# A change to a kernel

A Trainium2 kernel in Tile. Each change is traced through the code before it is run; then its result is given, and at the end why.

## The inputs

From the reference program:

~~~python
D_MODEL = 1024
BATCH = 1
SEQ = 1024
DEPTH = 1
ATT_HEADS = 4
ATT_HEAD_DIM = 64
ATT_Q_WIDTH = ATT_HEADS * 2 * ATT_HEAD_DIM
ATT_V_DIM = 2 * ATT_HEAD_DIM
ATT_V_WIDTH = ATT_HEADS * ATT_V_DIM
ROPE_THETA = 10000.0
Q_BLOCK = 128
SUBLN_EPS = 1e-5
CONV_WIDTH = D_MODEL // 2
CONV_K = 3
N_BRANCHES = 2
IN_SIZES = (ATT_Q_WIDTH, ATT_Q_WIDTH, ATT_V_WIDTH, CONV_WIDTH, CONV_WIDTH, CONV_WIDTH, N_BRANCHES * D_MODEL)
IN_COLS = sum(IN_SIZES)
N_GROUPS = 4
EXPERTS_PER_GROUP = 8
N_EXPERTS = N_GROUPS * EXPERTS_PER_GROUP
TOP_K = 2
EXPERT_FF = D_MODEL // 2
MOE_BLOCK = 128
LN_EPS = 1e-5
DEEPNORM_ALPHA = (2.0 * DEPTH) ** 0.25
DEEPNORM_BETA = (8.0 * DEPTH) ** -0.25
kernel_name = "hybrid_diffattn_shortconv_hmoe_deepnorm"
~~~

The reference program's inputs, by name, type and shape:

~~~text
x: float32 [1, 1024, 1024]
positions: int32 [1, 1024]
w_in: float32 [1, 1024, 5120]
b_gate: float32 [1, 2048]
lambda_q1: float32 [1, 64]
lambda_k1: float32 [1, 64]
lambda_q2: float32 [1, 64]
lambda_k2: float32 [1, 64]
subln_g: float32 [1, 128]
w_o_att: float32 [1, 512, 1024]
conv_w: float32 [1, 3, 512]
w_o_conv: float32 [1, 512, 1024]
w_mix_out: float32 [1, 1024, 1024]
ln1_g: float32 [1, 1024]
ln1_b: float32 [1, 1024]
w_router_group: float32 [1, 1024, 4]
b_router_group: float32 [1, 4]
w_router_expert: float32 [1, 1024, 32]
b_router_expert: float32 [1, 32]
w_exp_gate: float32 [1, 32, 1024, 512]
w_exp_up: float32 [1, 32, 1024, 512]
w_exp_down: float32 [1, 32, 512, 1024]
ln2_g: float32 [1, 1024]
ln2_b: float32 [1, 1024]
~~~

## The kernel

This version passes the check below. Parts that the changes do not touch are left out, as marked.

~~~python
import math
from contextlib import ExitStack
import numpy as np
import concourse.bass as bass
import concourse.tile as tile
from concourse import mybir
from concourse.bass_types import dram_disjoint_views
from concourse.masks import make_identity
from concourse._compat import with_exitstack
F32 = mybir.dt.float32
F32R = mybir.dt.float32r
BF16 = mybir.dt.bfloat16
# ... lines 13 to 16 left out
AX = mybir.AxisListType
PSUM = bass.MemoryType.PSUM
DRAM = bass.MemoryType.DRAM
P = 128
S = 1024
D = 1024
NT = S // P
KD = D // P
DW = D + 2
HEADS = 4
ALPHA = 2.0 ** 0.25
# ... lines 28 to 30 left out
MAGIC = 1.5 * 2.0 ** 23
# ... lines 32 to 35 left out
N_EXP = 32
NR = 40
LIMITS = (32.0, 64.0, 128.0, 160.0, 192.0)
LOT = 16
LOTS = 13
LOT_BITS = 4
# ... lines 42 to 46 left out
SLOT = list(range(RAW_BUFS))
# ... lines 48 to 64 left out
def constants(K):
    nc, tc = K.nc, K.tc
    G, V = nc.gpsimd, nc.vector
    const = K.const
    K.ident = const.tile([P, P], F32, name="ident")
    make_identity(nc, K.ident)
    K.cols = const.tile([P, 48], F32, name="cols")
    K.lam = const.tile([P, 2], F32, name="lam")
    K.epss = const.tile([P, 1], F32, name="epss")
    K.epsc = const.tile([P, 1], F32, name="epsc")
    G.memset(K.epsc, EPS)
    K.one1 = const.tile([P, 1], F32, name="one1")
    K.maskb = const.tile([P, P], BF16, name="maskb")
    K.identb = const.tile([P, P], BF16, name="identb")
    V.tensor_copy(K.identb, K.ident)
    K.ssq = const.tile([P, HEADS, NT], F32, name="ssq")
    K.L = const.tile([P, NT, 40], F32, name="L")
    K.gm = const.tile([P, NT, 8], F32, name="gm")
    K.em = const.tile([P, NT, 8], F32, name="em")
    K.aw = const.tile([P, NT, 2], F32, name="aw")
    K.second = const.tile([P, 256], F32, name="second")
    K.gidx = const.tile([P, 256], I32, name="gidx")
    K.sidx = const.tile([P, 256], I32, name="sidx")
    K.cmax = const.tile([P, 1], I32, name="cmax")
    K.cnt = const.tile([P, 32], I32, name="cnt")
    K.kind = const.tile([P, 32], I32, name="kind")
    dram = K.dram
    K.h_dram = dram.tile([S, DW], F32, name="h_dram")
    K.y_dram = dram.tile([2 * S, D], F32, name="y_dram")
    K.y_views = dram_disjoint_views(K.y_dram, 2 * N_EXP)
    K.g_dram = dram.tile([P, 16, S], F32, name="g_dram")
    K.z_dram = dram.tile([P, 4, S], F32, name="z_dram")
def small_inputs(K, tab, ps):
    nc = K.nc
    V, A, G, T, SY = nc.vector, nc.scalar, nc.gpsimd, nc.tensor, nc.sync
# ... lines 100 to 117 left out
    V.reduce_sum(lsum, lprod, axis=AX.X)
# ... lines 119 to 131 left out
    G.affine_select(mf, mf, pattern=[[-1, P]], compare_op=ALU.is_ge, fill=-3.0e38, base=0, channel_multiplier=1)
# ... lines 133 to 159 left out
def first_part(K, stL, stR):
    nc, tc = K.nc, K.tc
    V, A, G, T, SY = nc.vector, nc.scalar, nc.gpsimd, nc.tensor, nc.sync
# ... lines 163 to 167 left out
    K.qp = K.stM.enter_context(tc.tile_pool(name="qp", bufs=2, side="left", reuse_waits="tile"))
# ... lines 169 to 173 left out
    qkv = sr.enter_context(tc.tile_pool(name="qkv", bufs=1, side="right"))
    ks = [qkv.tile([P, 4, 512], F32, name=f"ks{g}") for g in range(2)]
    vs = qkv.tile([P, NT, 512], F32, name="vs")
    w1 = sr.enter_context(tc.tile_pool(name="w1", bufs=2, side="right"))
    s2 = ExitStack()
    w2 = s2.enter_context(tc.tile_pool(name="w2", bufs=2, side="right"))
    def piece(pool, src, k):
        raw = pool.tile([P, D], F32, name="wr")
        hi = pool.tile([P, D], F32R, name="wh")
        lo = pool.tile([P, D], F32R, name="wl")
        SY.dma_start(raw.rearrange("p (k f) -> p k f", k=k), src.rearrange("(k p) f -> p k f", p=P))
        split(hi, lo, raw)
        return hi.rearrange("p (k f) -> p k f", k=k), lo.rearrange("p (k f) -> p k f", k=k)
    with ExitStack() as st:
        tab = st.enter_context(tc.tile_pool(name="tab", bufs=1, side="right"))
        tmp = st.enter_context(tc.tile_pool(name="tmpB", bufs=2, side="right"))
# ... lines 190 to 194 left out
        def load_x(tb):
            xr = tmp.tile([P, D], F32, name="xr", bufs=3)
            SY.dma_start(xr, x2[tb * P:(tb + 1) * P, :])
            for kg in range(2):
                ps = pst.tile([P, 4, P], F32, name="ps")
                for k in range(4):
                    kk = kg * 4 + k
                    T.transpose(ps[:, k], xr[:, kk * P:(kk + 1) * P], ident)
# ... lines 203 to 206 left out
        pv = pst.tile([P, 4, P], F32, name="ps")
        qt, kt = small_inputs(K, tab, pv.rearrange("p a b -> p (a b)"))
        def rope(dst, ps, tabs, tb, v0):
# ... lines 210 to 212 left out
            sb = sn[:, tb][:, None, :].to_broadcast([P, 4, 32])
            u = tmp.tile([P, 2, 4, 32], F32, name="ropeu")
            V.tensor_mul(o.rearrange("p v (a d) -> p v a d", a=2), t.rearrange("p v (a d) -> p v a d", a=2),
                         ct[:, tb][:, None, None, :].to_broadcast([P, 4, 2, 32]))
            V.tensor_mul(u[:, 0], t[:, :, 32:64], sb)
            V.tensor_mul(u[:, 1], t[:, :, 0:32], sb)
            G.tensor_sub(o[:, :, 0:32], o[:, :, 0:32], u[:, 0])
            G.tensor_add(o[:, :, 32:64], o[:, :, 32:64], u[:, 1])
        for c in range(6):
# ... lines 222 to 224 left out
            for tb in range(NT):
# ... lines 226 to 228 left out
                ts = slice(tb * P, (tb + 1) * P)
                for k in range(KD):
                    T.matmul(ps, xh[:, k, ts], wh[k], start=k == 0, stop=False)
                    T.matmul(ps, xh[:, k, ts], wl[k], start=False, stop=False)
                    T.matmul(ps, xl[:, k, ts], wh[k], start=False, stop=k == KD - 1)
                if c < 2:
                    rope(qs, ps, qt, tb, (c % 2) * 4)
                elif c < 4:
                    rope(ks, ps, kt, tb, (c % 2) * 4)
                else:
                    A.copy(vs[:, tb, (c % 2) * 256:(c % 2) * 256 + 256], ps)
    def load_cols(pool, c0):
        return piece(pool, w_in2[:, c0:c0 + P], KD)
    def proj_T(ps, w, half):
        hi, lo = w
        hs = slice(half * 512, half * 512 + 512)
        for k in range(KD):
            T.matmul(ps, hi[:, k], xh[:, k, hs], start=k == 0, stop=False)
            T.matmul(ps, hi[:, k], xl[:, k, hs], start=False, stop=False)
            T.matmul(ps, lo[:, k], xh[:, k, hs], start=False, stop=k == KD - 1)
    cols = K.cols
    with ExitStack() as st:
        cv = st.enter_context(tc.tile_pool(name="cv", bufs=2, side="right", reuse_waits="tile"))
        pc = st.enter_context(tc.tile_pool(name="pc", bufs=5, space=PSUM, reuse_waits="tile"))
        n = 0
        for c in range(4):
# ... lines 255 to 259 left out
            u = cv.tile([P, S + 2], F32, name="u")
            G.memset(u[:, 0:2], 0.0)
            y = cv.tile([P, S], F32, name="y")
            for half in range(2):
                hs = slice(half * 512, half * 512 + 512)
                pcc = pc.tile([P, 512], F32, name="pc")
                proj_T(pcc, wcc, half)
                A.copy(y[:, hs], pcc)
            for half in range(2):
                hs = slice(half * 512, half * 512 + 512)
                pcx = pc.tile([P, 512], F32, name="pc")
                proj_T(pcx, wcx, half)
                V.tensor_mul(u[:, 2 + half * 512:514 + half * 512], y[:, hs], pcx)
            for half in range(2):
                hs = slice(half * 512, half * 512 + 512)
                b = half * 512
                V.tensor_scalar_mul(y[:, hs], u[:, b:b + 512], cols[:, c:c + 1])
                for j in (1, 2):
                    V.scalar_tensor_tensor(y[:, hs], u[:, b + j:b + j + 512], cols[:, j * 4 + c:j * 4 + c + 1],
                                           y[:, hs], op0=ALU.mult, op1=ALU.add)
                pcb = pc.tile([P, 512], F32, name="pc")
                proj_T(pcb, wcb, half)
                V.tensor_mul(y[:, hs], y[:, hs], pcb)
            SY.dma_start(K.z_dram[:, c], y)
    s2.close()
    K.psg = K.stP.enter_context(tc.tile_pool(name="psg", bufs=2, space=PSUM, reuse_waits="tile"))
    K.ps1 = K.stP.enter_context(tc.tile_pool(name="ps1", bufs=1, space=PSUM, reuse_waits="tile"))
# ... lines 287 to 289 left out
    kq = sr.enter_context(tc.tile_pool(name="kq", bufs=2, side="right", reuse_waits="tile"))
    pp = sr.enter_context(tc.tile_pool(name="pp", bufs=2, side="right", reuse_waits="tile"))
    sm = sr.enter_context(tc.tile_pool(name="sm", bufs=4, side="right", reuse_waits="tile"))
    LO, HI = slice(0, 64), slice(64, 128)
    def prep(h):
        kh = [kq.tile([P, S], F32R, name=f"kh{m}") for m in range(2)]
        kl = kq.tile([P, S], F32R, name="kl")
        qh = [kq.tile([P, S], F32R, name=f"qh{m}") for m in range(2)]
        for src, is_k in ((ks, True), (qs, False)):
            for g in range(2):
                gs = slice(g * 512, g * 512 + 512)
                ps = ps1.tile([P, 512], F32, name="tp")
                for b in range(4):
                    T.transpose(ps[:, b * P:(b + 1) * P], src[g][:, b, h * P:(h + 1) * P], ident)
                for m, (a, b) in enumerate(((LO, HI), (HI, LO))):
                    if is_k:
                        A.copy(kh[m][a, gs], ps[a])
                        V.tensor_sub(kl[a, gs], ps[a], kh[m][a, gs].bitcast(F32))
                        G.tensor_copy(kh[m][b, gs], kh[m][a, gs].bitcast(F32))
                    else:
                        A.copy(qh[m][a, gs], ps[a])
                        V.tensor_sub(qh[m][b, gs], ps[a], qh[m][a, gs].bitcast(F32))
        return [(kh[m], kl[a], qh[m], a) for m, a in enumerate((LO, HI))]
    def scores(maps, i):
# ... lines 314 to 316 left out
        for m in range(2):
            kh, kl, qh, a = maps[m]
            ps = psc.tile([P, S], F32, name="sc")
            for c in range(0, kw, 512):
                n = max(256, min(512, kw - c))
                q = qh[:, i * P:(i + 1) * P]
                T.matmul(ps[:, c:c + n], q, kh[:, c:c + n], start=True, stop=False)
                if c + 512 >= kw:
                    T.matmul(ps[:, i * P:kw], K.identb, K.maskb, start=False, stop=False, skip_group_check=True)
                T.matmul(ps[:, c:c + n], q[a], kl[:, c:c + n], start=False, stop=True)
            nm = sm.tile([P, 1], F32, name="nm")
            V.tensor_reduce(nm, ps[:, 0:kw], axis=AX.X, op=ALU.max, negate=True)
            p = pp.tile([P, S], F32, name=f"p{m}")
            A.activation(p[:, 0:kw], ps[:, 0:kw], AF.Exp, bias=nm, scale=1.0, accum_out=s[:, m:m + 1])
            res.append(p)
        return res, s
    def values(h, i, res, s):
# ... lines 334 to 336 left out
        V.reciprocal(r, s)
        V.tensor_mul(r, r, K.lam)
        A.activation(p0[:, 0:kw], p0[:, 0:kw], AF.Copy, scale=r[:, 0:1])
        V.scalar_tensor_tensor(p0[:, 0:kw], p1[:, 0:kw], r[:, 1:2], p0[:, 0:kw], op0=ALU.mult, op1=ALU.add)
        ct = pp.tile([P, S], F32, name="ct", bufs=1)
        po = ps1.tile([P, 512], F32, name="po")[:, 0:P]
        for g in range(0, i + 1, 4):
            nb = min(4, i + 1 - g)
            ps = ps1.tile([P, 512], F32, name="tp")
            for b in range(nb):
                T.transpose(ps[:, b * P:(b + 1) * P], p0[:, (g + b) * P:(g + b + 1) * P], ident)
            V.tensor_copy(ct[:, g * P:(g + nb) * P], ps[:, 0:nb * P])
            for b in range(nb):
                kb = g + b
                T.matmul(po, ct[:, kb * P:(kb + 1) * P], vs[:, kb, h * P:(h + 1) * P], start=kb == 0, stop=kb == i)
        A.copy(qs[i // 4][:, i % 4, h * P:(h + 1) * P], po)
        junk = kq.tile([P, P], F32, name="junk", bufs=1)
        A.activation(junk, po, AF.Square, accum_out=K.ssq[:, h, i:i + 1])
    def order(h):
        return range(NT) if h + 1 < HEADS else range(NT - 1, -1, -1)
    def head_scale(hs):
        A.activation(K.ssq[:, hs], K.ssq[:, hs], AF.Sqrt, bias=K.epss, scale=1.0 / P)
        V.reciprocal(K.ssq[:, hs], K.ssq[:, hs])
        for h in range(hs.start, hs.stop):
            for g in range(2):
                o = qs[g][:, :, h * P:(h + 1) * P]
                (G if h + 1 < HEADS else V).tensor_mul(o, o, K.ssq[:, h, g * 4:g * 4 + 4][:, :, None]
                                                       .to_broadcast([P, 4, P]))
    gw = {}
    def gates(n):
# ... lines 367 to 369 left out
        ps = psg.tile([P, 512], F32, name="psg")
        proj_T(ps, gw["w"], half)
        t = pp.tile([P, 512], F32, name="gt")
        A.activation(t, ps, AF.Tanh, bias=cols[:, 12 + c:13 + c], scale=0.5)
        SY.dma_start(K.g_dram[:, c, half * 512:half * 512 + 512], t)
# ... lines 375 to 377 left out
    for h in range(HEADS):
        for i in order(h):
            cur = scores(maps, i)
            for _ in range(2 if n < 8 else 1):
# ... lines 382 to 387 left out
            if pend is not None:
# ... lines 389 to 394 left out
    head_scale(slice(0, HEADS - 1))
    values(*pend)
    K.head_scale = head_scale
    K.conv0 = [psg.tile([P, 512], F32, name="psg") for _ in range(2)]
# ... lines 399 to 401 left out
def open_proj(K, stL, w1, piece):
    nc, tc = K.nc, K.tc
    K.mgA = K.stM.enter_context(tc.tile_pool(name="mgA", bufs=4, side="left", reuse_waits="tile"))
    K.m = [K.mgA.tile([P, 2, KD, P], F32R, name="m") for _ in range(4)]
    K.stZ = ExitStack()
    zp = K.stZ.enter_context(tc.tile_pool(name="zp", bufs=1, side="left", reuse_waits="tile"))
    K.zh = zp.tile([P, 4, S], F32R, name="zh")
    K.zl = zp.tile([P, 4, S], F32R, name="zl")
    for c in range(4):
        t = w1.tile([P, S], F32, name="wr")
# ... lines 412 to 414 left out
    K.wo_first = [(hi[:, :, 0:P], lo[:, :, 0:P])]
def out_T(K, ps, w, ah, al):
    hi, lo = w
    for k in range(4):
        for a, wt in ((ah, hi), (al, hi), (ah, lo)):
            for half in range(2):
                hs = slice(half * 512, half * 512 + 512)
                K.nc.tensor.matmul(ps[half], wt[:, k], a[:, k, hs], start=k == 0 and wt is hi and a is ah,
                                   stop=k == 3 and wt is lo)
def projections(K, stR):
    nc, tc = K.nc, K.tc
    V, A, G, T, SY = nc.vector, nc.scalar, nc.gpsimd, nc.tensor, nc.sync
    ident, cols = K.ident, K.cols
    K.tp = K.stZ.enter_context(tc.tile_pool(name="tpD", bufs=4, side="left", reuse_waits="tile"))
    K.wo = K.stZ.enter_context(tc.tile_pool(name="wo", bufs=1, side="left", reuse_waits="tile"))
    K.mgB = K.stM.enter_context(tc.tile_pool(name="mgB", bufs=4, side="right", reuse_waits="tile"))
    K.m += [K.mgB.tile([P, 2, KD, P], F32R, name="m") for _ in range(4)]
    K.wm0 = stR.enter_context(tc.tile_pool(name="wm0", bufs=1, side="right", reuse_waits="tile"))
    with ExitStack() as st:
        op = st.enter_context(tc.tile_pool(name="op", bufs=1, side="right", reuse_waits="tile"))
        oh = op.tile([P, 4, S], F32R, name="oh")
        ol = op.tile([P, 4, S], F32R, name="ol")
# ... lines 437 to 439 left out
        def pair():
            turn[0] += 1
            if turn[0] % 3 == 0:
                return [K.psg.tile([P, 512], F32, name="psg") for _ in range(2)]
            pa = pya.tile([P, S], F32, name="pa")
            return [pa[:, 0:512], pa[:, 512:1024]]
        def load_wo(w, d):
            raw = wo.tile([P, 4, P], F32, name="wor", bufs=2)
            SY.dma_start(raw, w[0][:, d * P:(d + 1) * P].rearrange("(k p) f -> p k f", p=P))
            hi = wo.tile([P, 4, P], F32R, name="woh", bufs=3)
            lo = wo.tile([P, 4, P], F32R, name="wol", bufs=3)
            split_into(nc, hi, lo, raw)
            return hi, lo
        def conv(d):
            t1 = K.tp.tile([P, S], F32, name="t")
            SY.dma_start(t1, K.g_dram[:, 8 + d])
            ps = K.conv0
            if d > 0:
                w = load_wo(K.w_o_conv, d)
                ps = pair()
                out_T(K, ps, w, K.zh, K.zl)
            for half in range(2):
                hs = slice(half * 512, half * 512 + 512)
                V.scalar_tensor_tensor(t1[:, hs], t1[:, hs], 1.0, ps[half], op0=ALU.add, op1=ALU.mult)
            return t1
        def att(d, t1):
            w = load_wo(K.w_o_att, d)
            t0 = K.tp.tile([P, S], F32, name="t")
            SY.dma_start(t0, K.g_dram[:, d])
            pa = pair()
            out_T(K, pa, w, oh, ol)
            for half in range(2):
                hs = slice(half * 512, half * 512 + 512)
                V.scalar_tensor_tensor(t0[:, hs], t0[:, hs], 1.0, pa[half], op0=ALU.add, op1=ALU.mult)
            V.tensor_add(t0, t0, t1)
            for tb in range(NT):
                ts = slice(tb * P, (tb + 1) * P)
                m = K.m[tb]
                A.activation(m[:, 0, d], t0[:, ts], AF.Copy, scale=0.5)
                V.scalar_tensor_tensor(m[:, 1, d], t0[:, ts], 0.5, m[:, 0, d].bitcast(F32), op0=ALU.mult,
                                       op1=ALU.subtract)
        for h in range(HEADS):
            if h == HEADS - 1:
                K.head_scale(slice(h, h + 1))
            for g in range(2):
                gs = slice(g * 512, g * 512 + 512)
                ps = K.ps1.tile([P, 512], F32, name=("tp", "po")[g])
                for b in range(4):
                    T.transpose(ps[:, b * P:(b + 1) * P], K.qs[g][:, b, h * P:(h + 1) * P], ident)
                A.activation(oh[:, h, gs], ps, AF.Copy, scale=cols[:, 28:29])
                V.scalar_tensor_tensor(ol[:, h, gs], ps, cols[:, 28:29], oh[:, h, gs].bitcast(F32),
                                       op0=ALU.mult, op1=ALU.subtract)
        t1 = conv(0)
        for d in range(8):
            nxt = conv(d + 1) if d + 1 < 8 else None
            att(d, t1)
            t1 = nxt
    K.stZ.close()
def mixing(K, stL, stR):
    nc, tc = K.nc, K.tc
    V, A, G, T, SY = nc.vector, nc.scalar, nc.gpsimd, nc.tensor, nc.sync
    ident = K.ident
    rp = stR.enter_context(tc.tile_pool(name="rp", bufs=1, side="right", reuse_waits="tile"))
    st = ExitStack()
    pm = st.enter_context(tc.tile_pool(name="pm", bufs=2, space=PSUM, reuse_waits="tile"))
    rps = st.enter_context(tc.tile_pool(name="rps", bufs=1, space=PSUM, reuse_waits="tile"))
    wm1 = stR.enter_context(tc.tile_pool(name="wm1", bufs=1, side="right", reuse_waits="tile"))
    wm = []
    for k in range(KD):
        raw = K.wm0.tile([P, D], F32, name="wmr", bufs=2)
        SY.dma_start(raw, K.w_mix[0][k * P:(k + 1) * P, :])
        pool = K.wm0 if k < 2 else wm1
        hi = pool.tile([P, D], F32R, name=f"wmh{k}")
        lo = pool.tile([P, D], F32R, name=f"wml{k}")
        split_into(nc, hi, lo, raw)
        wm.append((hi, lo))
    lg = rp.tile([P, D], F32, name="lg")
    SY.dma_start(lg, K.ln1_g.to_broadcast([P, D]))
    lb = rp.tile([P, D], F32, name="lb")
    SY.dma_start(lb, K.ln1_b.to_broadcast([P, D]))
    wr = rp.tile([P, KD, NR], F32, name="wr")
    G.memset(wr, 0.0)
    SY.dma_start(wr[:, :, 0:4], K.w_rg[0].rearrange("(k p) c -> p k c", p=P))
    SY.dma_start(wr[:, :, 8:40], K.w_re[0].rearrange("(k p) c -> p k c", p=P))
    rb = rp.tile([P, 40], F32, name="rb")
    G.memset(rb, -3.0e38)
    SY.dma_start(rb[:, 0:4], K.b_rg.to_broadcast([P, 4]))
    SY.dma_start(rb[:, 8:40], K.b_re.to_broadcast([P, 32]))
    pb = rps.tile([P, P], F32, name="pl")
    for k in range(KD):
        bb = rp.tile([P, P], F32, name="bb", bufs=2)
        V.tensor_copy(bb, K.cols[:, 40 + k:41 + k].to_broadcast([P, P]))
        T.matmul(pb[:, 0:NR], bb, wr[:, k], start=k == 0, stop=k == KD - 1)
    V.tensor_add(rb, rb, pb[:, 0:40])
    V.tensor_mul(wr[:, :, 0:40], wr[:, :, 0:40], K.cols[:, 32:40][:, :, None].to_broadcast([P, KD, 40]))
    io = rp.tile([P, P], F32, name="io")
# ... lines 536 to 543 stand in the diff
    ids = rp.tile([P, NT, 2], F32, name="ids")
    G.iota(ids, pattern=[[P, NT], [S, 2]], base=-4095, channel_multiplier=1, allow_small_or_imprecise_dtypes=True)
    trf = rp.tile([P, P], F32, name="trf")
    G.memset(trf, 1.0)
    G.affine_select(trf, trf, pattern=[[1, P]], compare_op=ALU.is_gt, fill=0.0, base=0, channel_multiplier=-1)
    tri = rp.tile([P, P], BF16, name="tri")
    V.tensor_copy(tri, trf)
    one = rp.tile([P, P], BF16, name="one")
    G.memset(one, 1.0)
    acc = rp.tile([P, 32], BF16, name="acc")
    G.memset(acc, 0.0)
    tab2 = rps.tile([P, 256], F32, name="tabp")
    def product(tbs):
        pss = [pm.tile([P, D], F32, name="pm") for _ in tbs]
        for k in range(KD):
            hi, lo = wm[k]
            for tb, ps in zip(tbs, pss):
                mh, ml = K.m[tb][:, 0], K.m[tb][:, 1]
                for i, (a, w) in enumerate(((mh, hi), (mh, lo), (ml, hi))):
                    for half in range(2):
                        hs = slice(half * 512, half * 512 + 512)
                        T.matmul(ps[:, hs], a[:, k], w[:, hs], start=k == 0 and i == 0,
                                 stop=k == KD - 1 and i == 2)
        return pss
    def norm(tb, ps):
        ts = slice(tb * P, (tb + 1) * P)
        xr = rp.tile([P, D], F32, name="xr", bufs=2)
# ... lines 571 to 590 stand in the diff
        A.activation(xr, r, AF.Square, accum_out=mu[:, 2:3])
        A.activation(mu[:, 3:4], mu[:, 2:3], AF.Sqrt, bias=K.epsc, scale=1.0 / D)
        V.reciprocal(mu[:, 3:4], mu[:, 3:4])
# ... lines 594 to 604 stand in the diff
        V.scalar_tensor_tensor(L, pl[:, 0:40], rstd, rb, op0=ALU.mult, op1=ALU.add)
# ... lines 606 to 611 stand in the diff
        V.tensor_mul(sel, L[:, 8:40].rearrange("p (g e) -> p g e", g=4), oh[:, :, None].to_broadcast([P, 4, 8]))
        es = t([8], F32, "es")
        V.reduce_sum(es, sel.rearrange("p g e -> p e g"), axis=AX.X)
# ... lines 615 to 620 stand in the diff
        V.tensor_tensor(E, io[:, 0:32][:, None, :].to_broadcast([P, 2, 32]),
                        ef[:, :, None].to_broadcast([P, 2, 32]), op=ALU.is_equal)
        sb = t([32], BF16, "sb")
        V.tensor_add(sb, E[:, 0], E[:, 1])
# ... lines 625 to 654 stand in the diff
        load_raw(K, len(K.RAW) - 1)
# ... lines 656 to 707 stand in the diff
        s = (K.w_eg[0], K.w_eu[0])[j % 2][e, (j // 2) * 512:(j // 2) * 512 + 512]
    else:
        s = K.w_ed[0][e, (j - 4) * 256:(j - 3) * 256]
    return s.rearrange("(k p) f -> p k f", p=P)
def piece_view(t, p):
    return t.rearrange("p (k f) -> p k f", k=4 if p % 6 < 4 else 2)
def load_raw(K, p):
    K.nc.sync.dma_start(piece_view(K.RAW[SLOT[p]][:, 0:2048], p), src_piece(K, ORDER[p // 6], p % 6))
def load_next(K, p):
    if p in NEXT:
        load_raw(K, NEXT[p])
def experts(K):
    nc, tc = K.nc, K.tc
    V, A, G, T, SY = nc.vector, nc.scalar, nc.gpsimd, nc.tensor, nc.sync
    ident = K.ident
    h_dram, y_dram = K.h_dram, K.y_dram
    gidx, sidx, cnt = K.gidx, K.sidx, K.cnt
    E = N_EXP
    NP = 6 * E
    view = piece_view
    def split(hi, lo, raw):
        split_into(nc, hi, lo, raw)
    def gcol(e, b=0):
        return gidx[:, b * E + ORDER[e]:b * E + ORDER[e] + 1]
    def scol(e, b=0):
        return sidx[:, b * E + ORDER[e]:b * E + ORDER[e] + 1]
    def weight(w, xs, second):
        V.scalar_tensor_tensor(w, xs[:, D + 1:DW], second, xs[:, D:D + 1], op0=ALU.mult, op1=ALU.add)
    def wcol(e, b=0):
        w = ep.tile([P, 1], F32, name=f"w{b}")
        weight(w, (XS, XS2)[b][e % X_BUFS], K.second[:, b * E + ORDER[e]:b * E + ORDER[e] + 1])
        return w
    def gather(xs, gi):
        G.indirect_dma_start(out=xs, out_offset=None, in_=h_dram,
                             in_offset=bass.IndirectOffsetOnAxis(ap=gi, axis=0),
                             bounds_check=S - 1, oob_is_err=False)
    def scatter(y, si, out=y_dram):
        G.indirect_dma_start(out=out, out_offset=bass.IndirectOffsetOnAxis(ap=si, axis=0), in_=y,
                             in_offset=None, bounds_check=2 * S - 1, oob_is_err=False)
    def mm(ps, xt, kx, w, first, last, n=4, fs=slice(0, 512)):
        xh, xl = xt
        hi, lo = w
        for k in range(n):
            T.matmul(ps, xh[:, kx + k], hi[:, k, fs], start=first and k == 0, stop=False)
            T.matmul(ps, xh[:, kx + k], lo[:, k, fs], start=False, stop=False)
            T.matmul(ps, xl[:, kx + k], hi[:, k, fs], start=False, stop=last and k == n - 1)
    with ExitStack() as st:
        rawC = K.stM.enter_context(tc.tile_pool(name="rawC", bufs=1, side="right", reuse_waits="tile"))
        rawB = K.stM.enter_context(tc.tile_pool(name="rawB", bufs=1, side="left", reuse_waits="tile"))
        xs = [rawB.tile([P, DW], F32, name=f"xs{i}") for i in range(2 * X_BUFS - 2)]
        for t in xs:
            G.memset(t, 0.0)
        for i, pool in enumerate([rawB] * RAW_B + [rawC] * RAW_C):
            K.RAW.append(pool.tile([P, 2048], F32, name=f"raw{RAW_A + i}"))
        rows = [K.RAW[i][:, c * D:c * D + D] for i in range(RAW_ROWS) for c in range(2)]
        G.memset(K.RAW[0][:, 2048:2 * DW], 0.0)
        XS, XS2 = xs[0::2] + [K.RAW[0][:, 0:DW]], xs[1::2] + [K.RAW[0][:, DW:2 * DW]]
        Y, yr = rows[2:5], rows[5]
        wp = st.enter_context(tc.tile_pool(name="wexp", bufs=1, side="left", reuse_waits="tile"))
        ep = st.enter_context(tc.tile_pool(name="ep", bufs=2, side="left", reuse_waits="tile"))
        pac = st.enter_context(tc.tile_pool(name="pac", bufs=1, space=PSUM, reuse_waits="tile"))
        ptp = st.enter_context(tc.tile_pool(name="ptp", bufs=3, space=PSUM, reuse_waits="tile"))
        RAW = K.RAW
        WS = [(wp.tile([P, 1024], F32R, name=f"whi{i}"), wp.tile([P, 1024], F32R, name=f"wlo{i}"))
              for i in range(W_BUFS)]
        XF = wp.tile([P, KD, P], F32, name="xf")
        XT = (wp.tile([P, KD, P], F32R, name="xh"), wp.tile([P, KD, P], F32R, name="xl"))
        XF2 = wp.tile([P, KD, P], F32, name="xf2")
        class Halves:
            def __init__(self, e):
                self.e, self.n, self.res = e, 0, []
            def fill(self, used):
                while self.n < min(used + W_BUFS, 10):
                    j, c = 1 + self.n // 2, self.n % 2
                    raw = RAW[SLOT[6 * self.e + j]]
                    hi, lo = WS[self.n % W_BUFS]
                    split(hi, lo, raw[:, c * 1024:c * 1024 + 1024])
                    k = 2 if j < 4 else 1
                    self.res.append((hi.rearrange("p (k f) -> p k f", k=k), lo.rearrange("p (k f) -> p k f", k=k)))
                    self.n += 1
        def x_tr(g):
            pt = ptp.tile([P, 4, P], F32, name="ptp")
            xs = XS[x_tr.e % X_BUFS]
            for k in range(4):
                T.transpose(pt[:, k], xs[:, (g * 4 + k) * P:(g * 4 + k + 1) * P], ident)
            return pt
        def x_put(pt, g):
            gs = slice(g * 4, g * 4 + 4)
            A.copy(XT[0][:, gs], pt)
            A.copy(XF[:, gs], pt)
            V.tensor_sub(XT[1][:, gs], pt, XT[0][:, gs].bitcast(F32))
        class NextX:
            def __init__(self, e):
                self.e, self.pt = e + 1, []
            def tr(self):
                if self.e < E:
                    x_tr.e = self.e
                    self.pt.append(x_tr(len(self.pt)))
            def put(self):
                for g, pt in enumerate(self.pt):
                    x_put(pt, g)
        def bank(i):
            return pac.tile([P, 512], F32, name=f"acc{i}")
# ... lines 811 to 820 left out
        def lot_cases(e):
            for case in tc.Switch({t: lots[e] for t in (mybir.EngineType.Pool, mybir.EngineType.SP)}, 1 << LOT_BITS):
                n = (min(case, LOTS - 1) + 1) * LOT if case + 1 < LOTS else 2 * P
                with tc.manual_schedule():
                    yield min(n, P), max(n - P, 0)
        class Rows:
            def __init__(self, e, xf, c0, m, yb):
                self.yb = yb
                self.raw = [view(RAW[SLOT[6 * e + j]][:, 0:2048], j) for j in range(6)]
                self.x = [xf[:, k, c0:c0 + m] for k in range(KD)]
                self.m, self.gu = m, [None, None]
            def gate_up(self, j, f):
# ... lines 833 to 835 left out
                for k in range(4):
                    for q in range(P // m):
                        w = self.raw[2 * j + (1 if q * m < 64 else 0)]
                        fs = HALF[f if m == 64 else q % 2]
                        T.matmul(self.gu[f][q * m:q * m + m, 0:256], self.x[j * 4 + k], w[:, k, fs],
# ... lines 841 to 844 left out
            def end(self):
                self.s = ep.tile([64, 512], F32, name="sr", bufs=1)
                self.h = ep.tile([P, 4, 64], F32, name="hr", bufs=1)[:, :, 0:self.m]
                for f in range(self.m // 32):
                    self.gate_up(1, f)
                    fs = HALF[f]
                    A.activation(self.s[:, fs], self.gu[f][64:128, 0:256], AF.Silu)
                    V.tensor_mul(self.s[:, fs], self.s[:, fs], self.gu[f][0:64, 0:256])
            def h_tr(self, fs):
                for f in fs:
                    pt = ptp.tile([P, 4, P], F32, name="ptp")
                    for k in range(2):
                        T.transpose(pt[:, k, 0:64], self.s[:, (f * 2 + k) * P:(f * 2 + k + 1) * P], ident[0:64, 0:64])
                    if self.m == 64:
                        V.tensor_copy(self.h[:, f * 2:f * 2 + 2], pt[:, 0:2, 0:64])
                    else:
                        V.tensor_copy(self.h.rearrange("p (f k) t -> p f k t", f=2),
                                      pt[:, 0:2, 0:64].rearrange("p k (f t) -> p f k t", f=2))
            def down(self, j):
# ... lines 864 to 867 left out
                for k in range(2):
                    for c in range(P // m):
                        T.matmul(self.yp[c * m:c * m + m, 0:n], self.h[:, j * 2 + k],
                                 self.raw[4 + j][:, k, c * n:c * n + n], start=j == 0 and k == 0,
                                 stop=j == 1 and k == 1)
            def put(self, y, xs, wt, r):
                m = self.m
                n = 8 * m
                for c in range(P // m):
                    cs = slice(c * n, c * n + n)
                    V.scalar_tensor_tensor(y[r:r + m, cs], self.yp[c * m:c * m + m, 0:n], wt[r:r + m],
                                           xs[r:r + m, cs], op0=ALU.mult, op1=ALU.add)
        HALF = (slice(0, 256), slice(256, 512))
        def small_arm(e, m):
# ... lines 882 to 884 left out
            last = m // 32 - 1
            with tc.manual_schedule():
# ... lines 887 to 892 left out
                r.h_tr(range(last))
                nx.tr()
                r.h_tr(range(last, last + 1))
# ... lines 896 to 901 left out
        def arm(e, more):
# ... lines 903 to 905 left out
            nr, last = sum(more), len(more) - 1
            def load(j):
                load_next(K, p0 + j)
            with tc.manual_schedule():
                g, u = bank(0), [bank(1), bank(2)]
                w = Halves(e)
                raw = view(RAW[SLOT[p0]][:, 0:2048], 0)
                w.fill(0)
                for k in range(4):
                    T.matmul(g, XF[:, k], raw[:, k], start=k == 0, stop=False)
# ... lines 916 to 924 left out
                A.activation(s, g, AF.Silu)
# ... lines 926 to 931 left out
                def h_tr(f):
                    pt = ptp.tile([P, 4, P], F32, name="ptp")
                    for k in range(2):
                        T.transpose(pt[:, k], s[:, (f * 2 + k) * P:(f * 2 + k + 1) * P], ident)
                    return pt
                def h_put(pt, f):
                    fs = slice(f * 2, f * 2 + 2)
                    A.copy(hh[:, fs], pt[:, 0:2])
                    V.tensor_sub(hl[:, fs], pt[:, 0:2], hh[:, fs].bitcast(F32))
# ... lines 941 to 944 left out
                def down(k):
                    for c in range(2):
                        mm(yp[c], (hh, hl), k, w.res[6 + k], k == 0, k == 3, n=1,
                           fs=slice(c * 512, c * 512 + 512))
                    w.fill(7 + k)
                def finish():
                    y, w = Y[e % Y_BUFS], wcol(e)
                    for c in range(2):
                        cs = slice(c * 512, c * 512 + 512)
                        V.scalar_tensor_tensor(y[:, cs], yp[c], w, XS[e % X_BUFS][:, cs], op0=ALU.mult,
                                               op1=ALU.add)
# ... lines 956 to 971 left out
                else:
                    for g in range(2):
                        pt = ptp.tile([P, 4, P], F32, name="ptp")
                        for k in range(4):
                            T.transpose(pt[:, k, 0:nr], XS2[e % X_BUFS][0:nr, (g * 4 + k) * P:(g * 4 + k + 1) * P],
                                        ident[0:nr, 0:nr])
                        A.copy(XF2[:, g * 4:g * 4 + 4, 0:nr], pt[:, :, 0:nr])
# ... lines 979 to 983 left out
                    for i, r in enumerate(rest):
                        r.begin()
                        if i == last:
# ... lines 987 to 989 left out
                        if i == last:
# ... lines 991 to 1002 left out
                        for j in range(2):
                            r.down(j)
                            if i == last:
                                load(4 + j)
                        r.put(yr, XS2[e % X_BUFS], w1, sum(more[:i]))
        kinds, lots = {}, {}
        def load_kind(e):
            v = nc.values_load(K.kind[0:1, ORDER[e]:ORDER[e] + 1], min_val=0,
                               max_val=(len(BLOCKS) << LOT_BITS) - 1)
            kinds[e] = v >> LOT_BITS
            lots[e] = v & ((1 << LOT_BITS) - 1)
# ... lines 1014 to 1024 left out
        for e in range(E):
            if e == E - 1:
                combine_first(K, e, [XS[i][:, 0:D] for i in range(X_BUFS) if i != e % X_BUFS])
            if 0 < e < E - X_BUFS + 1:
# ... lines 1029 to 1040 left out
    nmax = nc.values_load(K.cmax[0:1, 0:1], min_val=0, max_val=S)
    with tc.If(nmax > 2 * P, preferred_fallthrough_block=False):
        with ExitStack() as st:
            wp = st.enter_context(tc.tile_pool(name="wmany", bufs=1))
            pgu = st.enter_context(tc.tile_pool(name="pguM", bufs=1, space=PSUM, reuse_waits="tile"))
            ptp = st.enter_context(tc.tile_pool(name="ptpM", bufs=2, space=PSUM, reuse_waits="tile"))
            py = st.enter_context(tc.tile_pool(name="pyM", bufs=2, space=PSUM, reuse_waits="tile"))
            xs = wp.tile([P, DW], F32, name="xs")
            G.memset(xs, 0.0)
            def block(e, i):
# ... lines 1051 to 1053 left out
                G.tensor_copy(gi, gidx[:, bass.ds(col, 1)])
                G.tensor_copy(si, sidx[:, bass.ds(col, 1)])
                wi = wp.tile([P, 1], F32, name="wi", bufs=2)
                G.tensor_copy(wi, K.second[:, bass.ds(col, 1)])
# ... lines 1058 to 1060 left out
                for g in range(2):
                    ps = ptp.tile([P, 4, P], F32, name="ptp")
                    for k in range(4):
                        T.transpose(ps[:, k], xs[:, (g * 4 + k) * P:(g * 4 + k + 1) * P], ident)
                    split(xt[0][:, g * 4:g * 4 + 4], xt[1][:, g * 4:g * 4 + 4], ps)
                y = wp.tile([P, D], F32, name="y", bufs=1)
# ... lines 1067 to 1069 left out
                for j in range(6):
                    raw = K.spare[j % 2]
# ... lines 1072 to 1090 left out
                for c in range(2):
                    cs = slice(c * 512, c * 512 + 512)
# ... lines 1093 to 1099 left out
def combine_first(K, e, free):
    SY = K.nc.sync
# ... lines 1102 to 1104 left out
    K.spare = [K.RAW[i] for i in order[NT:NT + 2]]
    K.yrow = rows[0:2 * NT]
    K.lg2, K.lb2 = free
# ... lines 1108 to 1110 left out
def combine(K):
    nc, tc = K.nc, K.tc
    V, A, SY = nc.vector, nc.scalar, nc.sync
    with ExitStack() as st:
        fp = st.enter_context(tc.tile_pool(name="fp", bufs=3, side="right", reuse_waits="tile"))
        lg, lb = K.lg2, K.lb2
        for tb in range(NT):
# ... lines 1118 to 1120 left out
        def total(tb):
            hr, y1 = K.yrow[2 * tb:2 * tb + 2]
            mu = fp.tile([P, 4], F32, name="mu")
# ... lines 1124 to 1128 left out
        def norm(tb, hr, mu):
            V.reciprocal(mu[:, 3:4], mu[:, 3:4])
            V.scalar_tensor_tensor(hr, hr, mu[:, 1:2], lg, op0=ALU.subtract, op1=ALU.mult)
            V.scalar_tensor_tensor(hr, hr, mu[:, 3:4], lb, op0=ALU.mult, op1=ALU.add)
            SY.dma_start(K.out[0, tb * P:(tb + 1) * P, :], hr)
# ... lines 1134 to 1141 left out
def block_kernel(ctx: ExitStack, tc: tile.TileContext, x, positions, w_in, b_gate, lq1, lk1, lq2, lk2, subln_g,
                 w_o_att, conv_w, w_o_conv, w_mix, ln1_g, ln1_b, w_rg, b_rg, w_re, b_re, w_eg, w_eu, w_ed,
                 ln2_g, ln2_b, out):
    K = Ctx()
# ... lines 1146 to 1148 left out
    K.nc = tc.nc
    K.const = ctx.enter_context(tc.tile_pool(name="const", bufs=1, side="left"))
    K.dram = ctx.enter_context(tc.tile_pool(name="dram", bufs=1, space=DRAM))
    constants(K)
    K.stM = ctx.enter_context(ExitStack())
    K.stP = ExitStack()
# ... lines 1155 to 1180 left out
~~~

## The check

Each version is built for the chip and then run in the instruction-level simulator with its race detector on. The run must end, and the outputs must be finite and agree with the reference within bounds. A version can fail by a data race, a semaphore race, a deadlock, NaN or inf, wrong values, a read of memory that it has not written, or a refusal by the build. The simulator fills memory that was never written with NaN and refuses most reads of bytes that still belong to an earlier tile. Tile gives a tile its slot at its first write; tiles of one tag take their slots in the order in which the code first writes them, while other ready work may be reordered; a deadlock over slots is found when the kernel is built.

## Change 1, to the kernel above

~~~diff
--- before.py
+++ after.py
@@ -536,8 +536,6 @@
     G.iota(io, pattern=[[1, P]], base=0, channel_multiplier=0, allow_small_or_imprecise_dtypes=True)
     thr = rp.tile([P, 7], F32, name="thr")
     G.iota(thr, pattern=[[P, 7]], base=P, channel_multiplier=0, allow_small_or_imprecise_dtypes=True)
-    lot = rp.tile([P, LOTS - 1], F32, name="lot")
-    G.iota(lot, pattern=[[LOT, LOTS - 1]], base=LOT, channel_multiplier=0, allow_small_or_imprecise_dtypes=True)
     lim = rp.tile([P, len(LIMITS)], F32, name="lim")
     for i, n in enumerate(LIMITS):
         G.memset(lim[:, i:i + 1], n)
@@ -571,20 +569,23 @@
         SY.dma_start(xr, K.x[0][ts, :])
         r = rp.tile([P, D], F32, name="r", bufs=2)
         mu = rp.tile([P, 4], F32, name="mu", bufs=2)
+        last = tb == NT - 1
         V.scalar_tensor_tensor(r, xr, ALPHA, ps, op0=ALU.mult, op1=ALU.add, accum_out=mu[:, 0:1])
         V.tensor_scalar_mul(mu[:, 1:2], mu[:, 0:1], -1.0 / D)
-        V.tensor_scalar_add(r, r, mu[:, 1:2])
+        if last:
+            V.tensor_scalar_add(r[:, 0:512], r[:, 0:512], mu[:, 1:2])
+            A.activation(r[:, 512:D], r[:, 512:D], AF.Identity, bias=mu[:, 1:2])
+        else:
+            V.tensor_scalar_add(r, r, mu[:, 1:2])
         ht = rp.tile([P, KD, P], F32, name="ht")
-        if tb == NT - 1:
-            pt = pm.tile([P, D], F32, name="pm").rearrange("p (g k t) -> p g k t", g=2, k=4)
-            pts = [pt[:, 0], pt[:, 1]]
-        else:
-            pts = [None, None]
         for g in range(2):
-            ps = pts[g] if pts[g] is not None else rps.tile([P, 4, P], F32, name="rtp")
+            if last and g:
+                ps = pm.tile([P, D], F32, name="pm")[:, 0:512].rearrange("p (k t) -> p k t", k=4)
+            else:
+                ps = rps.tile([P, 4, P], F32, name="rtp")
             for k in range(4):
                 T.transpose(ps[:, k], r[:, (g * 4 + k) * P:(g * 4 + k + 1) * P], ident)
-            if tb == NT - 1 and g == 0:
+            if last and g == 0:
                 V.tensor_copy(ht[:, g * 4:g * 4 + 4], ps)
             else:
                 A.copy(ht[:, g * 4:g * 4 + 4], ps)
@@ -594,11 +595,16 @@
         pl = rps.tile([P, P], F32, name="pl")
         for k in range(KD):
             T.matmul(pl[:, 0:NR], ht[:, k], wr[:, k], start=k == 0, stop=k == KD - 1)
-        route(tb, pl, mu[:, 3:4])
-        V.scalar_tensor_tensor(xr, r, mu[:, 3:4], lg, op0=ALU.mult, op1=ALU.mult)
-        V.tensor_add(xr, xr, lb)
-        G.dma_start(K.h_dram[ts, 0:D], xr)
-    def route(tb, pl, rstd):
+        def store():
+            V.scalar_tensor_tensor(xr, r, mu[:, 3:4], lg, op0=ALU.mult, op1=ALU.mult)
+            V.tensor_add(xr, xr, lb)
+            G.dma_start(K.h_dram[ts, 0:D], xr)
+        if last:
+            store()
+        route(tb, pl, mu[:, 3:4], dispatch() if last else iter(()))
+        if not last:
+            store()
+    def route(tb, pl, rstd, side):
         L, gm, em = K.L[:, tb], K.gm[:, tb], K.em[:, tb]
         def t(shape, dt, name, bufs=2):
             return rp.tile([P] + shape, dt, name=name, bufs=bufs)
@@ -606,6 +612,7 @@
         V.max(gm, L[:, 0:8])
         gi = t([8], U32, "gi")
         V.max_index(gi, gm, L[:, 0:8])
+        next(side, None)
         oh = t([4], F32, "ohg")
         V.tensor_tensor(oh, io[:, 0:4], gi[:, 0:1].to_broadcast([P, 4]), op=ALU.is_equal)
         sel = t([4, 8], F32, "sel")
@@ -615,6 +622,7 @@
         V.max(em, es)
         ei = t([8], U32, "ei")
         V.max_index(ei, em, es)
+        next(side, None)
         ef = t([2], F32, "ef")
         V.scalar_tensor_tensor(ef, gi[:, 0:1].to_broadcast([P, 2]), 8.0, ei[:, 0:2], op0=ALU.mult, op1=ALU.add)
         E = t([2, 32], F32, "E")
@@ -625,30 +633,76 @@
         pr = rps.tile([P, 32], F32, name="pr")
         T.matmul(pr, one, acc, start=True, stop=False)
         T.matmul(pr, tri, sb, start=False, stop=True)
+        V.tensor_add(acc, acc, sb)
+        next(side, None)
         er = t([2, 32], F32, "er")
         V.tensor_mul(er, E, pr[:, None, :].to_broadcast([P, 2, 32]))
         rk = t([2], F32, "rk")
         V.reduce_sum(rk, er, axis=AX.X)
+        next(side, None)
+        V.tensor_mul(E, E, ids[:, tb][:, :, None].to_broadcast([P, 2, 32]))
         ge = t([2, 7], F32, "ge")
         V.tensor_tensor(ge, rk[:, :, None].to_broadcast([P, 2, 7]), thr[:, None, :].to_broadcast([P, 2, 7]),
                         op=ALU.is_ge)
+        next(side, None)
         gg = t([2], F32, "gg")
         V.reduce_sum(gg, ge, axis=AX.X)
+        next(side, None)
         V.scalar_tensor_tensor(rk, gg, -float(P), rk, op0=ALU.mult, op1=ALU.add)
+        next(side, None)
         R = t([2, P], F32R, "R", 1)
         V.tensor_tensor(R, io[:, 0:P][:, None, :].to_broadcast([P, 2, P]), rk[:, :, None].to_broadcast([P, 2, P]),
                         op=ALU.is_equal)
         og = t([2, 8], F32, "og")
         V.tensor_tensor(og, io[:, 0:8][:, None, :].to_broadcast([P, 2, 8]), gg[:, :, None].to_broadcast([P, 2, 8]),
                         op=ALU.is_equal)
-        V.tensor_mul(E, E, ids[:, tb][:, :, None].to_broadcast([P, 2, 32]))
         W = t([2, 8, 32], F32R, "W", 1)
         for c in range(2):
             V.tensor_mul(W[:, c], og[:, c][:, :, None].to_broadcast([P, 8, 32]),
                          E[:, c][:, None, :].to_broadcast([P, 8, 32]))
             T.matmul(tab2, R[:, c], W[:, c].rearrange("p g e -> p (g e)"),
                      start=tb == 0 and c == 0, stop=tb == NT - 1 and c == 1)
-        V.tensor_add(acc, acc, sb)
+        for _ in side:
+            pass
+    def dispatch():
+        aw = K.aw
+        ge = rp.tile([P, NT, 4], F32, name="wge")
+        gs = rp.tile([P, NT], F32, name="wgs")
+        es = rp.tile([P, NT], F32, name="wes")
+        V.tensor_sub(ge, K.L[:, :, 0:4], K.gm[:, :, 0:1].to_broadcast([P, NT, 4]))
+        A.activation(ge, ge, AF.Exp)
+        yield
+        V.tensor_sub(aw, K.em[:, :, 0:2], K.em[:, :, 0:1].to_broadcast([P, NT, 2]))
+        A.activation(aw, aw, AF.Exp)
+        A.activation(K.one1, K.epsc, AF.Silu)
+        yield
+        pc = K.pc = rps.tile([P, P], F32, name="pl")[:, 0:32]
+        T.matmul(pc, one, acc, start=True, stop=True)
+        V.reduce_sum(gs, ge, axis=AX.X)
+        V.reduce_sum(es, aw, axis=AX.X)
+        yield
+        lots = rp.tile([P, 32], F32, name="lots")
+        V.tensor_scalar(lots, pc, 1.0 / LOT, MAGIC - 0.5 - 0.5 / LOT, op0=ALU.mult, op1=ALU.add)
+        yield
+        V.tensor_scalar(lots, lots, -MAGIC, 0.0, op0=ALU.add, op1=ALU.max)
+        V.tensor_mul(es, es, gs)
+        yield
+        V.tensor_scalar_min(lots, lots, float(LOTS - 1))
+        V.reciprocal(es, es)
+        yield
+        V.tensor_sub(aw[:, :, 1], aw[:, :, 1], aw[:, :, 0])
+        V.scalar_tensor_tensor(aw, aw, 2.0 / ALPHA, es[:, :, None].to_broadcast([P, NT, 2]), op0=ALU.mult,
+                               op1=ALU.mult)
+        SY.dma_start(K.h_dram.rearrange("(t p) d -> p t d", p=P)[:, :, D:DW], aw)
+        yield
+        n = lim.shape[-1]
+        kf = rp.tile([P, 32, n], F32, name="kf")
+        ks = rp.tile([P, 32], F32, name="ks")
+        V.tensor_tensor(kf, pc[:, :, None].to_broadcast([P, 32, n]), lim[:, None, :].to_broadcast([P, 32, n]),
+                        op=ALU.is_gt)
+        V.reduce_sum(ks, kf, axis=AX.X)
+        V.scalar_tensor_tensor(ks, ks, float(1 << LOT_BITS), lots, op0=ALU.mult, op1=ALU.add)
+        V.tensor_copy(K.kind, ks)
     K.RAW = []
     def raw(pool, name):
         K.RAW.append(pool.tile([P, 2 * DW if name == "raw" else 2048], F32, name=name))
@@ -656,52 +710,28 @@
     raw(K.stM.enter_context(tc.tile_pool(name="rawX", bufs=1, side="left", reuse_waits="tile")), "raw")
     for _ in range(2):
         raw(K.qp, "qs")
-    for tbs in ((0, 1), (2,), (3,), (4,), (5,), (6,), (7,)):
+    for tbs in ((0, 1), (2,), (3,), (4,), (5,), (6,)):
         pss = product(tbs)
         for tb, ps in zip(tbs, pss):
             norm(tb, ps)
         for tb in tbs:
             raw((K.mgA, K.mgB)[tb // 4], "m")
-    free = rp.tile([P, D], F32, name="r", bufs=2)
-    sf = free[:, 0:256]
-    for cs in (slice(0, 32), slice(32, 256)):
-        V.tensor_scalar_add(sf[:, cs], tab2[:, cs], 4095.0)
-        V.tensor_scalar(K.second[:, cs], sf[:, cs], float(S), None, op0=ALU.is_ge)
-        V.scalar_tensor_tensor(K.gidx[:, cs], K.second[:, cs], -float(S), sf[:, cs], op0=ALU.mult, op1=ALU.add)
-        V.tensor_copy(K.sidx[:, cs], sf[:, cs])
-        if cs.start == 0:
-            pc = rps.tile([P, 32], F32, name="pr")
-            T.matmul(pc, one, acc, start=True, stop=True)
-            for table, bounds, n0 in ((None, lot, 256), (K.kind, lim, 640)):
-                n = bounds.shape[-1]
-                kf = free[:, n0:n0 + 32 * n].rearrange("p (e n) -> p e n", e=32)
-                V.tensor_tensor(kf, pc[:, :, None].to_broadcast([P, 32, n]), bounds[:, None, :].to_broadcast([P, 32, n]),
-                                op=ALU.is_gt)
-                ks = rp.tile([P, 32], F32, name=f"ks{n}")
-                V.reduce_sum(ks, kf, axis=AX.X)
-                if table is K.kind:
-                    V.scalar_tensor_tensor(ks, ks, float(1 << LOT_BITS), lots, op0=ALU.mult, op1=ALU.add)
-                    V.tensor_copy(K.kind, ks)
-                lots = ks
-    V.tensor_copy(K.cnt, pc)
-    cm = rp.tile([P, 1], F32, name="cm")
-    V.reduce_max(cm, pc, axis=AX.X)
-    V.tensor_copy(K.cmax, cm)
-    ge = rp.tile([P, NT, 4], F32, name="wge")
-    gs = rp.tile([P, NT], F32, name="wgs")
-    es = rp.tile([P, NT], F32, name="wes")
-    aw = K.aw
-    V.tensor_sub(ge, K.L[:, :, 0:4], K.gm[:, :, 0:1].to_broadcast([P, NT, 4]))
-    V.tensor_sub(aw, K.em[:, :, 0:2], K.em[:, :, 0:1].to_broadcast([P, NT, 2]))
-    A.activation(ge, ge, AF.Exp)
-    A.activation(aw, aw, AF.Exp)
-    V.reduce_sum(gs, ge, axis=AX.X)
-    V.reduce_sum(es, aw, axis=AX.X)
-    V.tensor_mul(es, es, gs)
-    V.reciprocal(es, es)
-    V.tensor_sub(aw[:, :, 1], aw[:, :, 1], aw[:, :, 0])
-    V.scalar_tensor_tensor(aw, aw, 2.0 / ALPHA, es[:, :, None].to_broadcast([P, NT, 2]), op0=ALU.mult, op1=ALU.mult)
-    SY.dma_start(K.h_dram.rearrange("(t p) d -> p t d", p=P)[:, :, D:DW], aw)
+    ps, = product((NT - 1,))
+    sf = rp.tile([P, 256], F32, name="sf")
+    with tc.manual_schedule():
+        A.activation(K.one1, K.epsc, AF.Sqrt)
+        raw(K.mgB, "m")
+        norm(NT - 1, ps)
+        pc = K.pc
+        for cs in (slice(0, 64), slice(64, 256)):
+            V.tensor_scalar_add(sf[:, cs], tab2[:, cs], 4095.0)
+            V.tensor_scalar(K.second[:, cs], sf[:, cs], float(S), None, op0=ALU.is_ge)
+            V.scalar_tensor_tensor(K.gidx[:, cs], K.second[:, cs], -float(S), sf[:, cs], op0=ALU.mult, op1=ALU.add)
+            V.tensor_copy(K.sidx[:, cs], sf[:, cs])
+        V.tensor_copy(K.cnt, pc)
+        cm = rp.tile([P, 1], F32, name="cm")
+        V.reduce_max(cm, pc, axis=AX.X)
+        V.tensor_copy(K.cmax, cm)
     st.close()
 def src_piece(K, e, j):
     if j < 4:
~~~

### Trace

1. Diff, hunk by hunk.
 - Setup: the `lot` threshold table in pool `rp` goes.
 - `norm`: for tb=7 the centring splits between VectorE and ScalarE. The g=1 transposes use half of a `pm` tile and g=0 uses `rtp`. `store()` moves before `route` for tb=7.
 - `route`: gains `side` and `next(side, None)` calls. The `acc` update and the `E` scaling move earlier.
 - `dispatch`: new generator with `wge`, `wgs`, `wes`, PSUM tag `pl` for `pc`, and `lots`, `kf`, `ks`. It writes `K.aw`, the h_dram tail columns and `K.kind`.
 - Tail: tb=7 runs in `tc.manual_schedule()`. The last `raw(K.mgB, "m")` precedes `norm`, a tile `sf` replaces `free`, and the `cs` slices become 64 + 192.

2. Split centring. `r[:, 0:512]` is written by VectorE and `r[:, 512:D]` by ScalarE, each with bias `mu[:, 1:2]` from the line above. The halves are disjoint and both lie in SBUF. Transposes k=0..3 of g=0 read columns 0..511 and g=1 reads 512..1023, so every byte is written first. Tile supplies the semaphores.

3. PSUM. `pm` takes 2 bufs × 4 KiB = 4 banks. `rps` takes `pl`, `tabp`, `rtp`, `pr`, one bank each, for 8 in all. For tb=7, `product` holds one `pm` slot. The g=1 tile needs the slot of tb=6, whose reader is the `V.scalar_tensor_tensor(r, xr, ALPHA, ps, ...)` of `norm(6)`, issued earlier. Could the manual order block there? No: that reader waits on nothing later.

4. Tag `pl`. The tb=7 `pl` is read last by `V.scalar_tensor_tensor(L, pl[:, 0:40], rstd, rb, ...)`, ahead of every `next`. `pc` takes the slot in segment 3 and no later `pl` tile follows, so `K.pc` stays valid for `K.cnt` and `reduce_max`.

5. Generator positions. The calls are: after `max_index(gi)`, after `max_index(ei)`, after `V.tensor_add(acc, acc, sb)`, after `rk`, after `ge`, after `gg`, after the second `rk`; then `for _ in side` drains. Segment 1 reads `K.L` and `K.gm`, both complete for tb=0..7. Segment 2 reads `K.em`, written by `V.max(em, es)` before. Segment 3 multiplies `one` by `acc`; the `acc` add now precedes it, and `pr` read the old `acc` in an earlier matmul. For tb=0..6 `iter(())` yields nothing. The order of data holds.

6. `E` scaling moved before `ge`. `er = E * pr` and `reduce_sum(rk, er)` come before it; `W` is the only later printed reader and wants scaled `E`. That closes the move.

7. `raw(K.mgB, "m")` before `norm(7)`. `mgB` has 4 slots held by `K.m[4..7]`; raws for tb=4,5,6 took three. The fourth needs `K.m[7]`, whose last readers are the matmuls of `product((7,))`, already issued. The SP load waits for them, then the `xr` load follows. `norm` needs that product anyway, so there is no cycle. Sizes match: 2·8·128·4 = 8192 bytes against 2048·4 = 8192.

8. `store()` before `route`: it reads `mu[:, 3:4]` after the reciprocal and writes `xr` and h_dram columns 0..D-1. The `aw` DMA writes D..DW-1, which are disjoint. `K.epsc` is memset in `constants` before the `K.one1` activations read it.

9. Tail: `sf` is a tile of its own, its slices 0..63 and 64..255 cover 256 columns, and each is written before it is read. `tab2` is read after the tb=7 c=1 matmul with `stop`. The `rp` growth is `kf` 640, `lots` 128, `ks` 128, `sf` 1024 bytes, less the removed tables: small.

10. The lot count. The removed code counted `pc > 16·(i+1)` for i=0..11, which is ceil(pc/16) − 1 limited to 0..12. The replacement is `V.tensor_scalar(lots, pc, 1.0 / LOT, MAGIC - 0.5 - 0.5 / LOT, op0=ALU.mult, op1=ALU.add)`, then `-MAGIC`, max 0, min 12. Does the constant survive? `MAGIC` is 1.5·2^23 = 12582912, and the wanted constant is 12582911.46875. In [2^23, 2^24) fp32 spacing is 1. The Trainium skill's page on DVE scalar operands states that an instruction immediate is fp32. The constant therefore becomes 12582911, and the offset −0.53125 becomes −1.

11. By hand.
 - pc=16: 1.0 + 12582911 = 12582912, minus `MAGIC` gives 0. Wanted 0.
 - pc=20: 1.25 + 12582911 = 12582912.25, stored as 12582912, gives 0. Wanted 1.
 - pc=66: 4.125 + 12582911 = 12582915.125 → 12582915, gives 3. Wanted 4.
 - pc=60: 3.75 + 12582911 = 12582914.75 → 12582915, gives 3. Wanted 3.
 
 So the result is round(pc/16) − 1: one low wherever pc mod 16 is 1..7, and at some ties of 8. The VectorE page says compute is FP32 internally, so no wider sum rescues it.

12. What the value drives. `ks` packs `lots` into the low 4 bits of `K.kind`; `load_kind` extracts `lots[e]`; `lot_cases` sets `n = (case + 1) * 16` and yields the row counts `min(n, P)` and `max(n - P, 0)`. With pc=66, case 3 gives 64 rows and two tokens of that expert fall outside. 32 experts share 2048 assignments, 64 on average, and with counts that vary many have a remainder of 1..7. The callers of `lot_cases` are left out. The yielded counts limit row transfers there, so the excess rows keep older contents: `xs` tiles are memset to zero and later hold finite rows of earlier experts. Should the scatter also be limited, some y_dram rows would stay unwritten and carry NaN; the printed lines do not settle which.

13. Weighing. Slots, tags, ordering and PSUM reuse close in steps 2 to 9. The one fault is the fp32 rounding of the lot constant, certain on every schedule for experts with such a remainder. It builds and runs. The expected failure is finite wrong outputs for the dropped tokens, with NaN from unwritten rows as the alternative.

Verdict before the run: it gives wrong values (chance of passing: 8 in 100).

### Result

The version produced NaN or inf.

~~~text
NonfiniteError: y_dram_86 has 3072 nan elements, 2.34375%
~~~

## Trying a fix

Steps 10 to 12 found the fault. The 3072 nan elements are 3 rows of D = 1024; at 2.34375%, the read of y_dram_86 covers 131072 elements, 128 rows: rows likely never scattered. The repair keeps the 0.53125 offset through fp32 and rounds on a separate add of MAGIC.

~~~diff
--- before.py
+++ after.py
@@ -683,5 +683,6 @@
         yield
         lots = rp.tile([P, 32], F32, name="lots")
-        V.tensor_scalar(lots, pc, 1.0 / LOT, MAGIC - 0.5 - 0.5 / LOT, op0=ALU.mult, op1=ALU.add)
+        V.tensor_scalar(lots, pc, 1.0 / LOT, -0.5 - 0.5 / LOT, op0=ALU.mult, op1=ALU.add)
+        V.tensor_scalar_add(lots, lots, MAGIC)
         yield
         V.tensor_scalar(lots, lots, -MAGIC, 0.0, op0=ALU.add, op1=ALU.max)
~~~

Counts up to 1024 divided by 16, less 0.53125, are exact in fp32. Each then lies within 0.46875 of ceil(pc/16) - 1, so adding MAGIC rounds to that integer; zero gives -1, which the max lifts. Count 20 now gives 1 and 66 gives 4. The patch adds one VectorE instruction and no tile. What remains is a second fault behind this one, in slots or in the manual order, which steps 2 to 9 argue against. Chance of passing: 90 in 100.

The patched version passed the check.

The run confirms that the rewritten lot count passes and that no fault behind it stops the check; the patched version was not run on a chip. The patch cures the fault by changing the arithmetic and adds no wait beyond its own dependence. It costs one VectorE instruction and gives up no part of the change. The lines shown have no second place to mend. The change's other hunks were tested only together. That the bad rows were never scattered rests on left-out callers, as "likely" admits.

## Why change 1 failed

The deciding rule is fp32 rounding of an immediate: the Trainium skill's page on DVE scalar operands gives the format, the code gives the constant. Before the change these lines were protected because `pc` was compared by `is_gt` with small multiples of 16, all exact, and no large constant took part.

On a chip (not run) the same fp32 rounding would leave those rows unwritten, holding old DRAM contents: harm.

The trace in hindsight. Steps 10 and 11 reached the cause. The wrong turn is in step 12 and its weighing in step 13: "The yielded counts limit row transfers there, so the excess rows keep older contents", after which the finite case was ranked first. That assumed the gather decides. Printed code pointed the other way: `y_dram` gets no memset in the lines shown, `scatter` is the printed writer of its rows, and the check fills unwritten memory with NaN. If row transfers are limited, scatters may be among them, and NaN is then met before any comparison of values.

Step 11 is also too wide. "one low wherever pc mod 16 is 1..7" fails for pc 1..7, where max 0 restores the lot, and from 208 on, where the cap of 12 does. Its "some ties of 8" holds: they are those with an odd quotient below 208, as at pc=24.

Step 12's "sets `n = (case + 1) * 16`" holds only for cases 0..11; from case 12 on the printed line gives `2 * P`, 256 rows. The passing run of the patched version agrees with steps 2 to 9, which found no second fault.

To carry over. When a threshold count is replaced by rounding through a 1.5·2^23 constant, work out what each immediate becomes in fp32 and whether the count still comes out right; a fractional offset folded into the large constant is lost, so apply it before that constant is added. If the result limits rows transferred, ask first whether the destination was ever written.
